# A change to a kernel

A Trainium2 kernel in Tile. Each change is traced through the code before it is run; then its result is given, and at the end why.

## The inputs

From the reference program:

~~~python
D_MODEL = 1024
BATCH = 1
SEQ = 256
DEPTH = 2
N_MEM = 256
N_MIXERS = 2
D_MIX = D_MODEL
ML_HEADS = 4
ML_HEAD_DIM = 192
ML_WIDTH = ML_HEADS * ML_HEAD_DIM
ML_CHUNK = 64
RG_WIDTH = 768
RG_BLOCKS = 8
RG_BLOCK_DIM = RG_WIDTH // RG_BLOCKS
RG_CONV = 4
RG_C = 8.0
XA_HEADS = 4
XA_HEAD_DIM = 64
XA_WIDTH = XA_HEADS * XA_HEAD_DIM
PEER_HEADS = 8
PEER_KEYS = 128
PEER_EXPERTS = PEER_KEYS * PEER_KEYS
PEER_HALF = 128
PEER_QDIM = 2 * PEER_HALF
PEER_TOPK = 16
PEER_TOK_BLOCK = 128
DN_ALPHA = (2 * DEPTH) ** 0.25
DN_BETA = (8 * DEPTH) ** -0.25
LN_EPS = 1e-5
N_A = (DEPTH + 1) // 2
N_B = DEPTH // 2
ML_IN = 4 * ML_WIDTH + 2 * ML_HEADS + XA_WIDTH
RG_IN = 2 * RG_WIDTH + XA_WIDTH
N_MIXERS_2 = 4
D_FF = 2816
EPS = 1e-6
S5_GROUP = 16
S5_GROUPS = D_MODEL // S5_GROUP
S5_STATE = 64
DT_MIN = 1e-3
DT_MAX = 1e-1
CONV_W = 31
GM_CHUNK = 128
GM_E = 2 * D_MODEL
GM_HEADS = 8
HEAD_DIM = 64
AT_HEADS = D_MODEL // HEAD_DIM
PATTERNS = ((128, 1), (512, 4), (2048, 16))
BLOCK = 128
def setup_inputs(seed=0):
    out = dict(first_inputs(seed))
    for name, value in second_inputs(seed + 1).items():
        if name != "x":
            out[name + "_2"] = value
    return out
def setup_inputs(seed=0):
    import zlib
    import numpy as np
    out = dict(_drawn_inputs(seed))
    spreads = {}
    factors = {'mlstm_norm_g': 8.0,
     'rglru_conv_b': 5.814,
     'rglru_b_a': 43.955,
     'rglru_b_x': 24.697,
     'peer_w_q': 5.595,
     'peer_subkeys': 5.583,
     'peer_u': 6.181,
     'peer_v': 5.592,
     's5_a_re_2': 200.0,
     's5_b_glu_2': 8.0,
     'cv_b_in_2': 8.0,
     'cv_dw_b_2': 5.117,
     'cv_ln_b_2': 8.0,
     'cv_b_out_2': 6.207,
     's5_a_im_2': 26.712,
     's5_log_dt_2': 28.576,
     's5_b_re_2': 37.168,
     's5_b_im_2': 36.848,
     's5_c_re_2': 37.264,
     's5_c_im_2': 37.32}
    for name, (base, spread) in spreads.items():
        noise = np.random.default_rng([zlib.crc32(name.encode()), seed]).standard_normal(out[name].shape)
        drawn = base * np.exp(spread * noise) if base else spread * noise
        out[name] = __import__('jax').numpy.asarray(drawn.astype(out[name].dtype))
    for name, factor in factors.items():
        out[name] = (out[name] * factor).astype(out[name].dtype)
    return out
~~~

## The kernel

This version passes the check below. Parts that the changes do not touch are left out, as marked.

~~~python
import math
from contextlib import ExitStack, contextmanager
import concourse.bass as bass
import concourse.tile as tile
from concourse import mybir
from concourse._compat import with_exitstack
from concourse.masks import make_identity
F32 = mybir.dt.float32
F32R = mybir.dt.float32r
I32 = mybir.dt.int32
U32 = mybir.dt.uint32
F16 = mybir.dt.float16
AF = mybir.ActivationFunctionType
ALU = mybir.AluOpType
AX = mybir.AxisListType
PSUM = bass.MemoryType.PSUM
DRAM = bass.MemoryType.DRAM
NOSYNC = mybir.DependencyInfo(mybir.DependencyClass.NoSync, mybir.DependencyReason.DATA)
P = 128
S = 256
D = 1024
ALPHA = 4.0 ** 0.25
NEG = -3.0e38
# ... lines 24 to 30 stand in the diff
LATE = (3, 4)
LOOK = 39
TAIL = (9, 1)
PARTS = (2,) * 40
S5Q = "sync"
S5P = "sync"
S5G = 4
S5U = (1, 3)
MAGIC = 12582912.0
TWO_PI = 2.0 * math.pi
C1 = 6.28125
C2 = 1.93500518798828125e-3
C3 = TWO_PI - C1 - C2
STAGES = ("m0", "p0", "m1", "p1", "f00", "s5", "f01", "f10", "cv", "f11")
class K:
    def __init__(self, ctx, tc, a):
        self.ctx, self.tc, self.nc, self.a = ctx, tc, tc.nc, a
        pool = lambda name, bufs, **kw: ctx.enter_context(tc.tile_pool(name=name, bufs=bufs, **kw))
        self.const = pool("const", 1)
        self.ring = pool("ring", 3)
        self.act = pool("act", 1)
        self.res = pool("res", 4)
        self.sm = pool("sm", 6)
        self.ps = pool("ps", 1, space=PSUM)
# ... lines 55 to 58 left out
        self.iota = self.const.tile([P, P], F32, name="iota")
        nc.gpsimd.iota(self.iota, pattern=[[1, P]], base=0, channel_multiplier=0,
# ... lines 61 to 66 left out
        self.iota4 = self.const.tile([P, P, 4], F16, name="iota4")
        nc.vector.tensor_copy(self.iota4, self.iota[:, :, None].to_broadcast([P, P, 4]))
    @contextmanager
    def in_order(self, on=True, last=None, only=None):
        block = self.nc.cur_bb.bb
        start = len(block.instructions)
        yield
        last = {} if last is None else last
        only = only and [getattr(self.nc, e).engine for e in only]
        for i in block.instructions[start:] if on else ():
            if only and i.engine not in only:
                continue
            if i.engine in last:
                self.tc.add_manual_dep(i, last[i.engine].name, NOSYNC, reason="in_order")
            last[i.engine] = i
    def acc(self, name="acc"):
        return self.ps.tile([P, 512], F32, tag="acc", name=name, bufs=4)
    def mmb(self, name="mmb"):
        return self.ps.tile([P, 512], F32, tag="mm", name=name, bufs=2)
    def trb(self, name="trb"):
        return self.ps.tile([P, 512], F32, tag="tr", name=name, bufs=2)
    def unit(self, src):
        nc = self.nc
        n = src.shape[2]
        k = src.shape[1]
        raw = self.ring.tile([P, 2048], F32, tag="raw", name="raw")
        rv = raw[:, : k * n].rearrange("p (k n) -> p k n", k=k)
        nc.sync.dma_start(rv, src)
        return self.split(rv, k, n)
    def split(self, rv, k, n):
        nc = self.nc
        h = self.ring.tile([P, 2048], F32R, tag="wh", name="wh")[:, : k * n].rearrange("p (k n) -> p k n", k=k)
        low = self.ring.tile([P, 2048], F32R, tag="wl", name="wl")[:, : k * n].rearrange("p (k n) -> p k n", k=k)
        self.since += 1
        with ExitStack() as st:
            if self.since in LATE:
                for ins in self.mark:
                    st.enter_context(self.tc.issue_after(ins))
            parts = PARTS[self.since - 1] if self.since <= len(PARTS) else 1
            for n0 in range(0, k, k // parts):
                ks = slice(n0, n0 + k // parts)
                self.split_to(h[:, ks], low[:, ks], rv[:, ks])
        return h, low
    def set_mark(self):
        ins = self.nc.cur_bb.bb.instructions
        engines = (self.nc.scalar.engine, self.nc.vector.engine)
        self.mark = [next(i for i in reversed(ins) if i.engine == e) for e in engines]
        self.since = 0
    def cols_folded(self, w, c0, n=256):
        return self.unit(w[:, c0:c0 + n].rearrange("(p k) c -> p k c", k=8))
# ... lines 117 to 129 left out
    def feat(self, out, w, f0, f1, x):
        for k in range(8):
            self.mm3(out, w[0][:, k, f0:f1], w[1][:, k, f0:f1], x[0][:, k, :], x[1][:, k, :], k == 0, k == 7)
    def tok(self, out, w, c0, c1, x, t):
        ts = slice(t * P, (t + 1) * P)
        for k in range(8):
            self.mm3(out, x[0][:, k, ts], x[1][:, k, ts], w[0][:, k, c0:c1], w[1][:, k, c0:c1], k == 0, k == 7)
    def proj(self, w, x, bias=None):
        banks = [[self.acc() for _ in range(2)] for _ in range(2)]
# ... lines 139 to 143 left out
        def part(u, t):
            wh, wl = units[u]
            ts = slice(t * P, (t + 1) * P)
            for kk in range(2):
                k = 2 * u + kk
                for hf in range(2):
                    cs = slice(hf * 512, hf * 512 + 512)
                    self.mm3(banks[t][hf], x[0][:, k, ts], x[1][:, k, ts], wh[:, kk, cs], wl[:, kk, cs],
                             k == 0 and not bias, k == 7)
        units = [self.rows(w, 0)]
        for t in range(2):
            part(0, t)
        units += [self.rows(w, u * 256) for u in range(1, 4)]
# ... lines 157 to 160 left out
    def feat_unit(self, w, x):
        ps = self.mmb()
        for f in range(2):
            self.feat(ps[:, f * S:(f + 1) * S], w, f * P, (f + 1) * P, x)
        return ps
    def feat_heads(self, ws, x, pool, tag="hd"):
        tm = []
        for t in range(2):
            ps = self.mmb()
            tmp = pool.tile([P, 2, S], F32, name="hd", tag=tag, bufs=2)
            for n, w in enumerate(ws):
                self.tok(ps[:, n * S:(n + 1) * S], w, 0, S, x, t)
                self.nc.scalar.activation(tmp[:, n], ps[:, n * S:(n + 1) * S], AF.Copy)
            tm.append(tmp)
        out = []
        for n in range(len(ws)):
            pt = self.trb()
            for t in range(2):
                for f in range(2):
                    self.nc.tensor.transpose(pt[:, f * S + t * P:f * S + (t + 1) * P], tm[t][:, n, f * P:(f + 1) * P], self.ident)
            out.append(pt)
        return out
    def split_to(self, h, low, src):
        self.nc.scalar.activation(h, src, AF.Copy)
        self.nc.vector.tensor_tensor(low, src, h.bitcast(F32), ALU.subtract)
    def tsplit(self, src, x, t, c0=0, n=8, fold=False):
        nc = self.nc
        ts = slice(t * P, (t + 1) * P)
        for g in range(0, n, 4):
            m = min(4, n - g)
            pt = self.trb()
            for c in range(m):
                col = self.folded(src, g + c) if fold else src[:, (g + c) * P:(g + c + 1) * P]
# ... lines 194 to 197 left out
    def folded(src, j):
        return src.rearrange("p (c j) -> p j c", j=8)[:, j]
# ... lines 200 to 213 left out
    def moments(self, src, width, mv):
        nc = self.nc
        n = len(src)
        st = self.sm.tile([P, n, 6], F32, tag="bnst", name="bnst")
        for j, s in enumerate(src):
            nc.vector.bn_stats(st[:, j, :], s)
        nc.vector.bn_aggr(mv, st)
    def residual_ln(self, x, banks, g, b, nxt):
        nc = self.nc
        new = []
        for t in range(2):
            v = self.res.tile([P, D], F32, tag="v", name="v", bufs=2)
            st = self.sm.tile([P, 2, 6], F32, tag="bnst2", name="bnst2")
            for hf in range(2):
                cs = slice(hf * 512, hf * 512 + 512)
                nc.vector.scalar_tensor_tensor(v[:, cs], x[t][:, cs], ALPHA, banks[t][hf], op0=ALU.mult, op1=ALU.add)
# ... lines 230 to 234 left out
            for hf in range(2):
                cs = slice(hf * 512, hf * 512 + 512)
                nc.vector.tensor_scalar(o[:, cs], v[:, cs], mv[:, 0:1], r, op0=ALU.subtract, op1=ALU.mult)
                nc.vector.tensor_tensor(o[:, cs], o[:, cs], g[:, cs], ALU.mult)
                nc.vector.tensor_tensor(o[:, cs], o[:, cs], b[:, cs], ALU.add)
            new.append(o)
# ... lines 241 to 243 left out
    def inv_rms(self, src, junk, half=False):
        nc = self.nc
        ss = self.sm.tile([P, 2], F32, tag="ss", name="ss")
        for j in range(2):
            nc.scalar.activation(junk[:, j * 512:j * 512 + 512], src[j], AF.Square, accum_out=ss[:, j:j + 1])
        v = self.sm.tile([P, 1], F32, tag="var", name="var")
        nc.vector.tensor_tensor(v, ss[:, 0:1], ss[:, 1:2], ALU.add)
        return self.rsqrt(v, 4e-6 if half else 1e-6, (4.0 if half else 1.0) / D)
    def rms_post(self, x, banks, g, half, nxt):
# ... lines 253 to 255 left out
        for t in range(2):
# ... lines 257 to 259 left out
            for hf in range(2):
                cs = slice(hf * 512, hf * 512 + 512)
                nc.vector.tensor_tensor(tmp[:, cs], banks[t][hf], g[:, cs], ALU.mult)
            for hf in range(2):
                cs = slice(hf * 512, hf * 512 + 512)
                nc.vector.scalar_tensor_tensor(o[:, cs], tmp[:, cs], r, x[t][:, cs], op0=ALU.mult, op1=ALU.add)
            new.append(o)
# ... lines 267 to 273 left out
    def memory_kv(self, pool, i):
# ... lines 275 to 284 left out
        ps = self.mmb()
        for f in range(2):
            self.feat(ps[:, f * S:(f + 1) * S], w, f * P, (f + 1) * P, mt)
        nc.scalar.activation(kx, ps.rearrange("p (f s) -> p f s", f=2), AF.Copy)
        w = self.cols(self.a["xattn_w_kv"][i], 256)
        ps = self.mmb()
        for t in range(2):
            self.tok(ps[:, t * S:(t + 1) * S], w, 0, 256, mt, t)
        nc.scalar.activation(vx, ps.rearrange("p (f s) -> p f s", f=2), AF.Copy)
        return kx, vx
    def cross_attention(self, pool, kv, xq, cat):
        nc = self.nc
        kx, vx = kv
        for hp in range(2):
            pr = pool.tile([P, 2, 2, S], F32, name="xprob", tag="xprob", bufs=1)
            for j in range(2):
# ... lines 301 to 305 left out
                nc.vector.tensor_reduce(mx, ps.rearrange("p (t s) -> p t s", t=2), AX.X, ALU.max, negate=True)
# ... lines 307 to 311 left out
                nc.vector.tensor_tensor(pr[:, :, j, :], pr[:, :, j, :], sm[:, :, None].to_broadcast([P, 2, S]), ALU.mult)
            for j in range(2):
# ... lines 314 to 323 left out
                r = slice(j * 64, j * 64 + 64)
                self.split_to(cat[0][r, 6 + hp, :], cat[1][r, 6 + hp, :], po[r, :S])
    def softplus_neg(self, pool, out, x, rows, n, tag):
        nc = self.nc
        mk = lambda nm: pool.tile([rows, n], F32, name=tag + nm, tag=tag + nm, bufs=1)
        e, u, l, m = mk("e"), mk("u"), mk("l"), mk("m")
        nc.vector.scalar_tensor_tensor(e, x, -1.0, x, op0=ALU.mult, op1=ALU.max)
        nc.scalar.activation(e, e, AF.Exp, scale=-1.0)
        nc.vector.tensor_scalar(u, e, 1.0, None, op0=ALU.add)
        nc.scalar.activation(l, u, AF.Ln)
        nc.vector.tensor_scalar(u, u, 1.0, None, op0=ALU.subtract)
        nc.vector.tensor_scalar(m, u, 0.0, None, op0=ALU.is_equal)
        nc.vector.tensor_tensor(u, u, m, ALU.add)
# ... lines 337 to 340 left out
        nc.vector.tensor_tensor(u, u, m, ALU.add)
        nc.vector.tensor_scalar(m, x, -1.0, 0.0, op0=ALU.mult, op1=ALU.max)
        nc.vector.tensor_tensor(out, u, m, ALU.add)
    def mlstm(self, x, xt, nxt, i=0):
        nc, a = self.nc, self.a
        W = a["mlstm_w_in"]
        with ExitStack() as st:
# ... lines 348 to 357 left out
            for t in range(2):
                pg = self.acc("pg")
                self.tok(pg[:, :8], (wgh, wgl), 0, 8, xt, t)
                nc.vector.tensor_tensor(gt[:, t, :], pg[:, :8], bg, ALU.add)
# ... lines 362 to 375 left out
            nc.vector.tensor_tensor_scan(B, one, lf, 0.0, op0=ALU.mult, op1=ALU.add)
            c = pool.tile([4, S], F32, name="c")
            nc.vector.tensor_tensor(c, gr[:, 0, :], B, ALU.subtract)
# ... lines 379 to 381 left out
            nc.vector.tensor_tensor(em, B, M, ALU.add)
# ... lines 383 to 386 left out
            for t in range(2):
                for j, r in enumerate((c, em)):
# ... lines 389 to 391 left out
            sel = pool.tile([4, 4, P], F32, name="sel")
            nc.vector.tensor_copy(sel, self.ident[:4, :4, None].to_broadcast([4, 4, P]))
            Wt = outer.tile([P, 4, 384], F32, name="Wt")
            for hp in range(2):
                pb = self.acc("pb")
                for j in range(2):
                    h = 2 * hp + j
                    nc.tensor.matmul(pb[:, j * S:(j + 1) * S], sel[:, h, :], nM, start=True, stop=True)
                    nc.vector.tensor_scalar(Wt[:, h, :256], pb[:, j * S:(j + 1) * S], cc[:, 0, 0, h:h + 1], 0.0,
                                            op0=ALU.add, op1=ALU.min)
                    nc.vector.tensor_scalar(Wt[:, h, 256:], pb[:, j * S + P:(j + 1) * S], cc[:, 1, 0, h:h + 1], 0.0,
                                            op0=ALU.add, op1=ALU.min)
            nc.scalar.activation(Wt, Wt, AF.Exp)
            for c0 in (0, 256):
                nc.gpsimd.affine_select(out=Wt[:, :, c0:c0 + P], in_=Wt[:, :, c0:c0 + P], pattern=[[0, 4], [1, P]],
                                        compare_op=ALU.is_ge, fill=0.0, base=0, channel_multiplier=-1)
            gates.close()
            pool = outer
            qT = pool.tile([P, 6, S], F32, name="qT")
            kT = pool.tile([P, 6, S], F32, name="kT")
            for dst, c0, sc in ((qT, 0, 1.0), (kT, 768, 192.0 ** -0.5)):
                for u in range(3):
                    w = self.cols(W, c0 + u * 256)
                    ps = self.mmb()
                    for f in range(2):
                        self.feat(ps[:, f * S:(f + 1) * S], w, f * P, (f + 1) * P, xt)
                    nc.scalar.activation(dst[:, 2 * u:2 * u + 2, :], ps.rearrange("p (f s) -> p f s", f=2), AF.Copy, scale=sc)
            pieces = (((0, 0, 128), (1, 0, 64)), ((1, 64, 128), (2, 0, 128)),
                      ((3, 0, 128), (4, 0, 64)), ((4, 64, 128), (5, 0, 128)))
            for h in range(4):
                ps = self.acc("pS")
                for n, (tl, p0, p1) in enumerate(pieces[h]):
                    nc.tensor.matmul(ps[:, :256], kT[p0:p1, tl, :P], qT[p0:p1, tl, :], start=n == 0, stop=n == 1)
                for n, (tl, p0, p1) in enumerate(pieces[h]):
                    nc.tensor.matmul(ps[:, 256:384], kT[p0:p1, tl, P:], qT[p0:p1, tl, P:], start=n == 0, stop=n == 1)
# ... lines 427 to 429 left out
            for h in range(4):
                w = self.cols(W, 1536 + h * 192, 192)
                ps = self.mmb()
                for t in range(2):
                    self.tok(ps[:, t * S:t * S + 192], w, 0, 192, xt, t)
                nc.scalar.activation(v[:, :, h, :192], ps.rearrange("p (t s) -> p t s", t=2)[:, :, :192], AF.Copy)
            xq = pool.tile([P, 2, S], F32, name="xq")
            w = self.cols(W, 3080)
            ps = self.mmb()
            for f in range(2):
                self.feat(ps[:, f * S:(f + 1) * S], w, f * P, (f + 1) * P, xt)
            nc.scalar.activation(xq, ps.rearrange("p (f s) -> p f s", f=2), AF.Copy, scale=0.125)
# ... lines 442 to 445 left out
            for u in range(3):
                w = self.cols(W, 2304 + u * 256)
                ps = self.mmb()
                for t in range(2):
                    self.tok(ps[:, t * S:(t + 1) * S], w, 0, 256, xt, t)
                nc.scalar.activation(sg[:, :, u * 256:(u + 1) * 256], ps.rearrange("p (t s) -> p t s", t=2), AF.Sigmoid)
            nc.vector.tensor_tensor(sg, sg, ng[:, None, :].to_broadcast([P, 2, 768]), ALU.mult)
            for t in range(2):
# ... lines 454 to 456 left out
                for hp in range(2):
                    ps = self.acc("num")
                    nps.append(ps)
# ... lines 460 to 477 left out
                for h in range(4):
                    nc.vector.tensor_scalar(hm[:, h * 192:(h + 1) * 192], nps[h // 2][:, (h % 2) * S:(h % 2) * S + 192],
                                            mv[:, h, 0:1], r[:, h:h + 1], op0=ALU.subtract, op1=ALU.mult)
# ... lines 481 to 487 left out
    def rglru(self, x, xt, nxt, i=1):
        nc, a = self.nc, self.a
        W = a["rglru_w_in"]
        with ExitStack() as st:
# ... lines 492 to 494 left out
            for j, nm in enumerate(("rglru_conv_b", "rglru_b_a", "rglru_b_x", "rglru_lam")):
# ... lines 496 to 511 left out
            for g in range(8):
                lo, hi = g * 96, g * 96 + 96
                for it in range(lo // P, (hi - 1) // P + 1):
                    for ot in range(lo // P, (hi - 1) // P + 1):
                        if (it, ot) not in pairs:
                            pairs.append((it, ot))
# ... lines 518 to 526 left out
            heads = self.feat_heads([self.cols(W, 768 + n * 256) for n in range(2)], xt, pool)
            for u in range(3):
                ps = heads[u] if u < 2 else self.feat_unit(self.cols(W, 768 + u * 256), xt)
                nc.scalar.activation(xr[:, 2 * u:2 * u + 2, 4:], ps.rearrange("p (f s) -> p f s", f=2), AF.Copy)
            w = self.cols(W, 1536)
            ps = self.mmb()
            for f in range(2):
                self.feat(ps[:, f * S:(f + 1) * S], w, f * P, (f + 1) * P, xt)
            nc.scalar.activation(xq, ps.rearrange("p (f s) -> p f s", f=2), AF.Copy, scale=0.125)
            xc = pool.tile([P, 6, S], F32, name="xc")
            for c in range(6):
                nc.vector.tensor_scalar(xc[:, c, :], xr[:, c, 4:S + 4], col[:, 18 + c:19 + c], col[:, 24 + c:25 + c],
                                        op0=ALU.mult, op1=ALU.add)
                for k in range(3):
                    nc.vector.scalar_tensor_tensor(xc[:, c, :], xr[:, c, 1 + k:S + 1 + k], col[:, 6 * k + c:6 * k + c + 1],
                                                   xc[:, c, :], op0=ALU.mult, op1=ALU.add)
            r = pool.tile([P, 6, S], F32, name="r")
            ig = pool.tile([P, 6, S], F32, name="ig")
            for nm, dst, b0 in (("rglru_w_a", r, 30), ("rglru_w_x", ig, 36)):
                for ot in range(6):
                    ps = self.acc("pgate")
                    src = [n for n, p in enumerate(pairs) if p[1] == ot]
                    for j, n in enumerate(src):
                        nc.tensor.matmul(ps[:, :S], wb[nm][:, n, :], xc[:, pairs[n][0], :], start=j == 0, stop=j == len(src) - 1)
# ... lines 551 to 558 left out
            nc.vector.scalar_tensor_tensor(r, xc, 1.0, r, op0=ALU.add, op1=ALU.mult)
            nc.scalar.activation(r, r, AF.Sqrt, scale=-1.0)
            nc.vector.tensor_tensor(r, r, ig, ALU.mult)
            for c in range(6):
                nc.vector.tensor_tensor_scan(hh[:, c, :], aa[:, c, :], r[:, c, :], 0.0, op0=ALU.mult, op1=ALU.add)
# ... lines 564 to 566 left out
            for u in range(3):
                w = self.cols(W, u * 256)
                ps = self.mmb()
                for f in range(2):
                    self.feat(ps[:, f * S:(f + 1) * S], w, f * P, (f + 1) * P, xt)
                nc.scalar.activation(gg[:, 2 * u:2 * u + 2, :], ps.rearrange("p (f s) -> p f s", f=2), AF.Gelu)
            kv = self.memory_kv(outer, i)
            cat = self.acts("cat", outer)
            self.cross_attention(pool, kv, xq, cat)
            for u in range(3):
                us = slice(2 * u, 2 * u + 2)
                nc.vector.tensor_tensor(gg[:, us, :], gg[:, us, :], hh[:, us, :], ALU.mult)
                self.split_to(cat[0][:, us, :], cat[1][:, us, :], gg[:, us, :])
            g = self.bcast(a["ln1_g"][i])
            b = self.bcast(a["ln1_b"][i])
# ... lines 582 to 594 stand in the diff
        with ExitStack() as st:
            top = st.enter_context(tc.tile_pool(name="peer", bufs=1))
            look = ExitStack()
            lpool = look.enter_context(tc.tile_pool(name="look", bufs=1, side="right"))
            gd = self.dram.tile([P, 16, P, 16], F32, name=f"gd{i}")
            ad = self.dram.tile([P, LOOK - KEEP - HOLD, 2, S], F32, name=f"ad{i}")
            sel = [lpool.tile([P, S], F16, name=f"sel{j}") for j in range(4)]
            u, v = a["peer_u"][i], a["peer_v"][i]
            acts, ust, vst, gt = {}, {}, {}, {}
            blocks = lambda q: q >= LOOK or q in BLK
            slots, order = {}, {}
            def pair(nm, q):
                if slots:
                    return slots["u"][0] if (nm, q) == ("v", 63) else slots[nm][q % 2]
                return [self.ring.tile([P, 2048], F32R, tag=t, name=nm + t) for t in ("wh", "wl")]
            def take_slots(q, n):
                tile_of = lambda tag, dt=F32R: self.ring.tile([P, 2048], dt, tag=tag, name="s" + tag)
                flat = lambda p: [w.rearrange("p k c n -> p (k c n)") if len(w.shape) == 4 else w.rearrange("p k n -> p (k n)") for w in p]
                slots["u"] = {n % 2: flat(ust[n][1:3]), 1 - n % 2: [tile_of("wh"), tile_of("wl")]}
                slots["v"] = {q % 2: flat(vst[q][:2]), 1 - q % 2: [tile_of("raw"), tile_of("raw")]}
                slots["r"] = tile_of("raw", F32)
            def u_load(q):
                raw = slots["r"] if slots else self.ring.tile([P, 2048], F32, tag="raw", name="raw")
                rows = u[q * 256:q * 256 + 256, :]
                if blocks(q):
                    rv = raw.rearrange("p (b c) -> p b c", b=8)
                    src = rows.rearrange("(b e) (i c) -> i e b c", b=8, i=4)
                    for n in range(4):
                        nc.sync.dma_start(rv[32 * n:32 * n + 32], src[n])
                else:
                    raw = raw.rearrange("p (k n) -> p k n", k=2)
                    nc.sync.dma_start(raw, rows.rearrange("(k p) c -> p k c", p=P))
                ust[q] = raw
            def u_trans(q, s):
# ... lines 629 to 631 left out
                raw, uh, ul = ust[q][:3]
                k, g = divmod(s, 2)
                if blocks(q):
                    if slots:
                        if s == 0:
                            t = [top.tile([P, 8, P], F32, name="ut", tag="ut", bufs=2) for _ in range(2)]
                            for k in range(2):
                                nc.vector.transpose(out=t[k].rearrange("p j (g e) -> p g j e", g=4),
                                                    in_=raw[:, k * 1024:(k + 1) * 1024].rearrange("p (g e j) -> p g j e", g=4, j=8))
                            for k in range(2):
                                self.split_to(uh[:, k], ul[:, k], t[k])
                    elif s < 2:
                        t = top.tile([P, 8, P], F32, name="ut", tag="ut", bufs=2)
                        nc.vector.transpose(out=t.rearrange("p j (g e) -> p g j e", g=4),
                                            in_=raw[:, s * 1024:(s + 1) * 1024].rearrange("p (g e j) -> p g j e", g=4, j=8))
# ... lines 647 to 649 left out
                    if s == 3:
                        ust[q] = (raw, uh, ul)
                    return
                pt = self.acc() if s in UTA else self.trb()
                for c in range(4):
                    nc.tensor.transpose(pt[:, c * P:(c + 1) * P], self.folded(raw[:, k], 4 * g + c), self.ident)
                self.split_to(uh[:, k, 4 * g:4 * g + 4, :], ul[:, k, 4 * g:4 * g + 4, :], pt.rearrange("p (c n) -> p c n", c=4))
            def u_mm(q, s):
                raw, uh, ul = ust[q][:3]
                k, g = divmod(s, 2)
                if s == 0:
                    ust[q] = (raw, uh, ul, self.mmb("pP"))
                ps = ust[q][3]
                for c in range(4 * g, 4 * g + 4):
                    self.mm3(ps[:, k * S:(k + 1) * S], uh[:, k, c, :], ul[:, k, c, :], xt[0][:, c, :], xt[1][:, c, :],
# ... lines 665 to 682 left out
            def v_load(q):
# ... lines 684 to 687 left out
                if q > LOOK - KEEP:
                    vst[q] = [self.res.tile([P, 1, D], F32, tag="v", name="vraw", bufs=2) for _ in range(2)]
                else:
                    vst[q] = [self.ring.tile([P, 2048], F32, tag="raw", name="raw").rearrange("p (k n) -> p k n", k=2)]
                for k, raw in enumerate(vst[q]):
                    nc.sync.dma_start(raw, rows[:, k:k + raw.shape[1]])
# ... lines 694 to 696 left out
            def v_prep(q):
# ... lines 698 to 703 left out
                for k, raw in enumerate(vst[q]):
                    n = raw.shape[1]
                    self.split_to(vh[:, k:k + n], vl[:, k:k + n], raw)
                c = acts.pop(q)
# ... lines 708 to 713 left out
            def v_mm(q, s):
                vh, vl, ch, cl = vst[q]
                k, t = divmod(s, 2)
                ts = slice(t * P, (t + 1) * P)
                for hf in range(2):
                    cs = slice(hf * 512, hf * 512 + 512)
                    self.mm3(banks[t][hf], ch[:, k, ts], cl[:, k, ts], vh[:, k, cs], vl[:, k, cs],
                             q == 0 and k == 0, q == 63 and k == 1)
            def ahead():
                u_load(0)
                for s in range(4):
                    u_trans(0, s)
                n = 0
                for q in range(LOOK):
                    while n < min(q + depth[0], LOOK):
                        n += 1
                        u_load(n)
                    for s in range(4):
                        u_trans(q + 1, s)
                        u_mm(q, s)
                        yield
            depth = [DEP[0]]
            gen = ahead()
            with tc.tile_pool(name="route", bufs=1) as pool:
                with self.in_order(bool(IOR), None, IOR):
                    self.route(pool, xt, i, sel, gen)
            with tc.tile_pool(name="build", bufs=1) as pool:
                depth[0] = DEP[1]
                with self.in_order(bool(IOB), None, IOB):
                    self.build_gates(pool, sel, gd, gen)
            for _ in gen:
                pass
            dense = st.enter_context(tc.tile_pool(name="dense", bufs=1))
            un = LOOK
            banks = [[self.acc("py") for _ in range(2)] for _ in range(2)]
            released = False
            g_load(0)
            v_load(0)
            v_load(1)
            v_prep(0)
            for q in range(64):
                fresh = un < 64 and un - q <= KEEP
                if q == LOOK - KEEP:
                    take_slots(q, un)
                    u_load(un + 1)
                with self.in_order(fresh, order):
# ... lines 760 to 781 left out
            b = self.bcast(a["ln2_b"][i])
            nxt.load()
            return self.residual_ln(x, banks, g, b, nxt)
    def route(self, pool, xt, i, sel, gen):
        nc, a = self.nc, self.a
        sk = pool.tile([P, 2, P], F32, name="sk")
        nc.sync.dma_start(sk, a["peer_subkeys"][i].rearrange("h k c -> k h c"))
        skT = pool.tile([P, 2, P], F32, name="skT")
        pt = self.trb()
        for h in range(2):
            nc.tensor.transpose(pt[:, h * P:(h + 1) * P], sk[:, h, :], self.ident)
        nc.vector.tensor_copy(skT, pt[:, :2 * P].rearrange("p (h k) -> p h k", h=2))
        mk = lambda nm, shp, dt=F32: pool.tile(shp, dt, name=nm, tag=nm, bufs=1)
        sv = [mk(f"sv{t}", [P, 8, 2, 16]) for t in range(2)]
        si = [mk(f"si{t}", [P, 8, 2, 16], U32) for t in range(2)]
# ... lines 797 to 855 stand in the diff
            nc.vector.tensor_tensor(gw, fv[t], fv[t][:, :, 0:1].to_broadcast([P, 8, 16]), ALU.subtract)
            nc.scalar.activation(gw, gw, AF.Exp)
            gs = self.sm.tile([P, 8], F32, tag="gs", name="gs")
            nc.vector.tensor_reduce(gs, gw, AX.X, ALU.add)
            nc.vector.reciprocal(gs, gs)
            nc.vector.tensor_tensor(gw, gw, gs[:, :, None].to_broadcast([P, 8, 16]), ALU.mult)
            for _ in range(NX[3]):
                next(gen, None)
            pt = self.trb()
            for f in range(2):
                nc.tensor.transpose(pt[:, f * P:(f + 1) * P], ix[t][:, f].rearrange("p h k -> p (h k)"), self.ident)
            nc.tensor.transpose(pt[:, 2 * P:3 * P], gw.rearrange("p h k -> p (h k)"), self.ident)
            for j in range(2):
                nc.vector.tensor_copy(sel[j][:, ts], pt[:, j * P:(j + 1) * P])
            gws = mk("gws", [P, P])
            nc.vector.tensor_scalar(gws, pt[:, 2 * P:3 * P], 2.0 ** 15, None, op0=ALU.mult)
            nc.vector.tensor_copy(sel[2][:, ts], gws)
            nc.vector.tensor_tensor(sel[3][:, ts], gws, sel[2][:, ts], ALU.subtract)
    def build_gates(self, pool, sel, gd, gen):
        nc = self.nc
        stg = {}
        def one_hot(n, oh, js):
            for j in js if n < 32 else ():
                o = pool.tile([P, 2, P, 4], F16, name=f"oh{j}", tag=f"oh{j}", bufs=2)
                sc = sel[j][:, n * 8:n * 8 + 8].rearrange("p (g t) -> p g t", g=2)[:, :, None, :].to_broadcast([P, 2, P, 4])
                if j < 2:
                    nc.vector.tensor_tensor(o, self.iota4[:, None].to_broadcast([P, 2, P, 4]), sc, ALU.is_equal)
                else:
                    nc.vector.tensor_tensor(o, oh[1], sc, ALU.mult)
                oh.append(o)
        def gates(n, oh, g):
# ... lines 887 to 890 left out
            for q in range(4):
                cs = slice(q * P, (q + 1) * P)
# ... lines 893 to 895 left out
            nc.scalar.activation(stg[tb][:, :, c0:c0 + 4].rearrange("p i t -> p t i"),
                                 pg.rearrange("p (t i) -> p t i", t=4), AF.Copy, scale=2.0 ** -15)
            if b8 == 1 and g == 1:
                nc.scalar.dma_start(gd[:, tb], stg.pop(tb))
        oh, coming = [], []
        one_hot(0, oh, range(4))
        for n in range(32):
            for g in range(2):
                one_hot(n + 1, coming, (2 * g, 2 * g + 1))
                next(gen, None)
                gates(n, oh, g)
            oh, coming = coming, []
    def ffn(self, x, xt, nxt, l, n, filler=()):
        nc, a = self.nc, self.a
        filler = iter(filler)
        w1, w3, w2 = a["ffn_w1"][l, n], a["ffn_w3"][l, n], a["ffn_w2"][l, n]
        with ExitStack() as st:
# ... lines 913 to 915 left out
            banks = [[self.acc("py") for _ in range(2)] for _ in range(2)]
            pend = []
            def down(e, t):
                gh, gl, w, k, first, last = e
                ts = slice(t * P, (t + 1) * P)
                for hf in range(2):
                    cs = slice(hf * 512, hf * 512 + 512)
# ... lines 923 to 930 left out
            def up_tokens(wa, wb, w):
                es = [(*slot(f), w, f, f == 0, False) for f in range(2)]
                gs = []
                for t in range(2):
                    ps = self.mmb("pf")
                    self.tok(ps[:, :S], wa, 0, S, xt, t)
                    self.tok(ps[:, S:], wb, 0, S, xt, t)
                    gs.append(gated(ps[:, :S], ps[:, S:], "fs"))
                def turn():
                    for f in range(2):
# ... lines 941 to 944 left out
                        pend.append(es[f])
                return turn
            for j in range(11):
# ... lines 948 to 951 left out
                else:
                    raw = self.ring.tile([P, 2048], F32, tag="raw", name="raw").rearrange("p (k n) -> p k n", k=2)
                    nc.sync.dma_start(raw, w2[j * 256:, :].rearrange("(k p) c -> p k c", p=P))
                    w = [pool.tile([P, 2, D], F32R, name=nm, bufs=1) for nm in ("fwh", "fwl")]
                    self.split_to(w[0], w[1], raw)
# ... lines 957 to 959 left out
                for f in range(2):
                    ps = self.mmb("pf")
                    self.feat(ps[:, :S], wa, f * P, (f + 1) * P, xt)
                    self.feat(ps[:, S:], wb, f * P, (f + 1) * P, xt)
# ... lines 964 to 970 left out
                    for _ in range(NX[4]):
                        next(filler, None)
# ... lines 973 to 975 left out
                    pend.append((gh, gl, w, f, False, j == 10 and f == 1))
# ... lines 977 to 980 left out
    def turns(self, pool, out, x, n, add, tag):
# ... lines 982 to 984 left out
        if add:
            nc.vector.tensor_scalar(out, x, add, None, op0=ALU.add)
            y = out
        nc.vector.tensor_scalar(k, y, MAGIC, MAGIC, op0=ALU.add, op1=ALU.subtract)
        nc.vector.tensor_tensor(out, y, k, ALU.subtract)
    @staticmethod
    def s5_views(p):
        out, o = [], 0
        for n in (128, 128, 64, 64, 160, 160, 128):
            if o == p[0].shape[1]:
                p, o = p[1:], 0
            out.append(p[0][:, o:o + 4 * n].rearrange("p (t q) -> p t q", t=4))
            o += 4 * n
        return out[0:2], out[4:6], out[6], out[2], out[3]
    def s5_prepare(self):
# ... lines 1000 to 1003 left out
        with ExitStack() as st:
# ... lines 1005 to 1008 left out
            M, A, SB = ALU.mult, ALU.add, ALU.subtract
# ... lines 1010 to 1014 left out
            nc.vector.tensor_copy(rows[:, 2, :].rearrange("p (g q) -> p g q", g=2), ld[:, :, None].to_broadcast([32, 2, 64]))
# ... lines 1016 to 1075 left out
            nc.vector.tensor_scalar(hi.bitcast(U32), w1.bitcast(U32), 0xFFFFF000, None, op0=ALU.bitwise_and)
            tt(lo, w1, hi, SB)
            pts = T("s5pts", (P, 16))
            nc.vector.tensor_copy(pts[:, :8], self.iota[:, :8])
            nc.vector.tensor_scalar(pts[:, 8:], self.iota[:, :8], 8.0, None, op0=M)
            ag, ag2, agk = T("s5ag", (P, 32, 16), "w0"), T("s5ag2", (P, 32, 16), "w1"), T("s5agk", (P, 32, 16), "w2")
            pb = pts[:, None, :].to_broadcast([P, 32, 16])
            tt(ag, pb, hi[:, :, None].to_broadcast([P, 32, 16]), M)
            nc.vector.tensor_scalar(agk, ag, MAGIC, MAGIC, op0=A, op1=SB)
            tt(ag, ag, agk, SB)
            tt(ag2, pb, lo[:, :, None].to_broadcast([P, 32, 16]), M)
# ... lines 1087 to 1095 left out
            yield
# ... lines 1097 to 1099 left out
            fb = [f[:, :, None].to_broadcast([P, 32, 16]) for f in (fr, fi)]
# ... lines 1101 to 1103 left out
            for ct, nm in zip(C, ("s5_c_re", "s5_c_im")):
                yield
                craw = T("s5craw", (P, 8, 2, 64), "big")
                src = a[nm].rearrange("(m g) h p -> (g h) m p", g=8)
                for d in range(2):
                    nc.sync.dma_start(craw[:, :, d, :], src)
# ... lines 1110 to 1120 left out
            yield
            WT = (T("s5wtr", (P, 4, 16)), T("s5wti", (P, 4, 16)))
            for m in range(8):
                yield
                ts = slice(4 * m, 4 * m + 4)
                xw, ow, tz, ct, sn_ = self.s5_views([p])
                ov = [o.rearrange("p t (k g h) -> p t k g h", k=5, g=2) for o in ow]
                for k in range(4):
                    if k:
                        lb = [x[:, ts, None].to_broadcast([P, 4, 16]) for x in L[k]]
                        cmul(WT, lb, [x[:, ts, :] for x in BB], (P, 4, 16), "s5cm4")
                        yield
# ... lines 1133 to 1135 left out
                    for j in range(2):
                        for g in range(2):
                            gs = slice(64 * g, 64 * g + 64)
                            nc.scalar.activation(z[j][gs, :, 3 - k, g, :], w[j][gs], AF.Copy)
                for k in range(5):
                    if k:
                        lb = [x[:, ts, None].to_broadcast([P, 4, 16]) for x in L[k]]
                        cmul(WT, lb, [x[:, ts, :] for x in C], (P, 4, 16), "s5cm4")
                        yield
# ... lines 1145 to 1147 left out
                    for j in range(2):
                        for g in range(2):
                            gs = slice(64 * g, 64 * g + 64)
                            nc.scalar.activation(ov[j][gs, :, k, g, :], w[j][gs], AF.Copy, scale=-1.0 if j else 1.0)
                yield
                for j in range(2):
# ... lines 1154 to 1156 left out
                    nc.scalar.activation(xw[j], pt.rearrange("p (t q) -> p t q", t=4), AF.Copy)
                yield
                pk_ = self.mmb("pK")
# ... lines 1160 to 1164 left out
                for k in range(4):
                    nc.scalar.activation(tz[32 * k:32 * k + 32, :, 32 * k:], kv[:, :, :P - 32 * k], AF.Copy)
                cb, sb_ = ct.rearrange("p t (x y) -> p t x y", x=8), sn_.rearrange("p t (x y) -> p t x y", x=8)
                lo_ = lambda x: x[:, ts, None, :8].to_broadcast([P, 4, 8, 8])
                hi_ = lambda x: x[:, ts, 8:, None].to_broadcast([P, 4, 8, 8])
# ... lines 1170 to 1178 left out
    def s5(self, x, xt, nxt, l=0):
        nc, a = self.nc, self.a
        with ExitStack() as st:
# ... lines 1182 to 1195 left out
            wk = scan.enter_context(self.tc.tile_pool(name="s5scan", bufs=1))
# ... lines 1197 to 1201 left out
            def turn(dst, src, d):
                for t in range(4):
                    dma(d[:, :, :, t, :].rearrange("m k i c -> i m k c"), src[32 * t:32 * t + 32])
                dma(dst, d.rearrange("m k i t c -> (k i) m t c"))
            def u_in(u, ps):
                ms = slice(2 * u, 2 * u + 2)
                nc.scalar.activation(uT[:, ms], ps.rearrange("p (f c k) -> p f k c", f=2, k=4), AF.Copy)
# ... lines 1209 to 1215 left out
            def scan_m(m):
# ... lines 1217 to 1223 left out
                nc.scalar.activation(mg[:, :, 1:], self.s5m4[:, 4 * m:4 * m + 4, None].to_broadcast([P, 4, 63]), AF.Copy)
                xv = px.rearrange("p (j t c) -> p j t c", j=2, t=4)
                cb = ct[:, None].to_broadcast([P, 2, 4, 64])
                sb_ = sn[:, None].to_broadcast([P, 2, 4, 64])
                mk = lambda nm: wk.tile([P, 2, 4, 64], F32, name=nm, tag=nm, bufs=2)
                ca, sa = mk("s5ca"), mk("s5sa")
                tt(ca, xv, cb, ALU.mult)
                tt(sa, xv, sb_, ALU.mult)
                tt(ca[:, 0], ca[:, 0], sa[:, 1], ALU.add)
                tt(ca[:, 1], ca[:, 1], sa[:, 0], ALU.subtract)
# ... lines 1234 to 1274 left out
            heads = self.feat_heads([self.cols(a["s5_w_in"], n * 256) for n in range(2)], xt, wk, "s5ca")
# ... lines 1276 to 1309 left out
    def conv(self, x, xt, nxt, l=1):
        nc, a = self.nc, self.a
        with ExitStack() as st:
# ... lines 1313 to 1365 left out
            pm = self.acc("pmean")
# ... lines 1367 to 1385 left out
        self.k, self.norm, self.fold, self.xt, self.gain = k, norm, fold, None, None
# ... lines 1387 to 1400 left out
        k.tsplit(x, self.xt, t, fold=self.fold)
# ... lines 1402 to 1409 left out
def body(ctx, tc, a, out, stages=STAGES):
# ... lines 1411 to 1416 left out
    for t in range(2):
        xt = k.res.tile([P, D], F32, tag="x", name="x")
# ... lines 1419 to 1463 left out
    for name, (src, shape) in _VIEWS.items():
# ... lines 1465 to 1472 left out
~~~

## The check

Each version is built for the chip and then run in the instruction-level simulator with its race detector on. The run must end, and the outputs must be finite and agree with the reference within bounds. A version can fail by a data race, a semaphore race, a deadlock, NaN or inf, wrong values, a read of memory that it has not written, or a refusal by the build. The simulator fills memory that was never written with NaN and refuses most reads of bytes that still belong to an earlier tile. Tile gives a tile its slot at its first write; tiles of one tag take their slots in the order in which the code first writes them, while other ready work may be reordered; a deadlock over slots is found when the kernel is built. The race detector takes semaphore waits and drains, with what follows from them, as order. Queue order serves between TensorE's matmuls and transposes, except in the row-tile case below; on another engine it does not order a compute instruction's write after an earlier compute instruction's read, whatever the distance. It also counts as data races, when nothing orders them, two engines on one PSUM bank and 32-partition quadrant, reads included; two matmuls from different row tiles of one tiling mode into one bank and quadrant; and two Pool instructions in which different Q7 cores both read or both write the same 16 partitions, the cores being counted from each operand's start partition. A wait on an engine's compute instruction covers its earlier compute instructions. Most reads of SBUF or PSUM bytes last written under another tensor's name are refused, padding included.

## Change 1, to the kernel above

~~~diff
--- before.py
+++ after.py
@@ -24,7 +24,10 @@
 NPE = 12
 UTA = (1,3)
 DEP = (1, 3)
-IOR = ()
+RATE = (2.,.65,.8)
+SPN = 3
+LPN = 1
+IOR = ("tensor","vector","scalar")
 IOB = ("tensor","vector","scalar","sync")
 BLK = frozenset(range(1,39,2))
 NX = (4, 2, 2, 2, 4)
@@ -582,13 +585,18 @@
             nxt.load()
             banks = self.proj(a["w_out"][i], cat)
             return self.residual_ln(x, banks, g, b, nxt)
-    def top16(self, src, val, idx):
+    def top16(self, *args):
         nc = self.nc
-        nc.vector.max(val[:, 0:8], src)
-        nc.vector.max_index(idx[:, 0:8], val[:, 0:8], src)
-        nc.vector.match_replace(src, val[:, 0:8], src, NEG)
-        nc.vector.max(val[:, 8:16], src)
-        nc.vector.max_index(idx[:, 8:16], val[:, 8:16], src)
+        for src, val, idx in args:
+            nc.vector.max(val[:, 0:8], src)
+        for src, val, idx in args:
+            nc.vector.max_index(idx[:, 0:8], val[:, 0:8], src)
+        for src, val, idx in args:
+            nc.vector.match_replace(src, val[:, 0:8], src, NEG)
+        for src, val, idx in args:
+            nc.vector.max(val[:, 8:16], src)
+        for src, val, idx in args:
+            nc.vector.max_index(idx[:, 8:16], val[:, 8:16], src)
     def peer(self, x, xt, nxt, i):
         nc, a, tc = self.nc, self.a, self.tc
         HOLD, KEEP = 11, 3
@@ -797,59 +805,112 @@
         fv = [mk(f"fv{t}", [P, 8, 16]) for t in range(2)]
         fp = [mk(f"fp{t}", [P, 8, 16], U32) for t in range(2)]
         ix = [mk(f"ix{t}", [P, 2, 8, 16]) for t in range(2)]
-        for h in range(8):
-            if h == 0:
-                heads = self.feat_heads([self.cols_folded(a["peer_w_q"][i], n * 256) for n in range(2)], xt, pool)
-            ps = heads[h] if h < 2 else self.feat_unit(self.cols_folded(a["peer_w_q"][i], h * 256), xt)
+        credit = [0.0]
+        def tick(cost, rate):
+            credit[0] += cost * rate
+            while credit[0] >= 1.0:
+                credit[0] -= 1.0
+                next(gen, None)
+        def weights(h):
+            if h < 8:
+                raw = self.ring.tile([P, 2048], F32, tag="raw", name="raw").rearrange("p (k n) -> p k n", k=8)
+                nc.sync.dma_start(raw, a["peer_w_q"][i][:, h * 256:h * 256 + 256].rearrange("(p k) c -> p k c", k=8))
+                units[h] = raw
+        def project(h):
+            if h >= 8:
+                return
+            yield
+            yield
+            if h >= 2:
+                w = units.pop(h)
+                ps = self.mmb()
+                for f in range(2):
+                    self.feat(ps[:, f * S:(f + 1) * S], w, f * P, (f + 1) * P, xt)
+                    if f == 0:
+                        yield
+                heads[h] = ps
             qT = pool.tile([P, 2, S], F32, name="pq", tag="pq", bufs=2)
-            nc.scalar.activation(qT, ps.rearrange("p (f s) -> p f s", f=2), AF.Copy)
-            next(gen, None)
+            nc.scalar.activation(qT, heads.pop(h).rearrange("p (f s) -> p f s", f=2), AF.Copy)
+            yield
             pss = self.acc("psc")
             for t in range(2):
                 for f in range(2):
                     nc.tensor.matmul(pss[:, (2 * t + f) * P:(2 * t + f + 1) * P], qT[:, f, t * P:(t + 1) * P],
                                      skT[:, f, :], start=True, stop=True)
-            sc = pool.tile([P, 4, P], F32, name="sc", tag="sc", bufs=2)
-            nc.scalar.activation(sc, pss.rearrange("p (f s) -> p f s", f=4), AF.Copy)
+            sc[h] = pool.tile([P, 4, P], F32, name="sc", tag="sc", bufs=2)
+            nc.scalar.activation(sc[h], pss.rearrange("p (f s) -> p f s", f=4), AF.Copy)
+        def candidates(h):
             for t in range(2):
-                for f in range(2):
-                    self.top16(sc[:, 2 * t + f, :], sv[t][:, h, f, :], si[t][:, h, f, :])
+                self.top16(*((sc[h][:, 2 * t + f, :], sv[t][:, h, f, :], si[t][:, h, f, :]) for f in range(2)))
+                yield 2.0
+            cds = []
+            for t in range(2):
                 cd = pool.tile([P, 112], F32, name="cd", tag="cd", bufs=2)
                 for c0, a0, na, nb in ((0, 0, 4, 16), (64, 4, 12, 4)):
                     nc.vector.tensor_tensor(cd[:, c0:c0 + na * nb].rearrange("p (a b) -> p a b", a=na),
                                             sv[t][:, h, 0, a0:a0 + na, None].to_broadcast([P, na, nb]),
                                             sv[t][:, h, 1, None, 0:nb].to_broadcast([P, na, nb]), ALU.add)
-                self.top16(cd, fv[t][:, h, :], fp[t][:, h, :])
-                for _ in range(NX[0] - t):
-                    next(gen, None)
-            if h % 4 == 3:
-                hs = slice(h - 3, h + 1)
-                for t in range(2):
-                    sif = mk("sif", [P, 4, 2, 16], F16)
-                    nc.vector.tensor_copy(sif, si[t][:, hs])
-                    ti = mk("ti", [P, 4, 4, 16], U32)
-                    nc.vector.tensor_scalar(ti[:, 0], fp[t][:, hs], 4, None, op0=ALU.logical_shift_right)
-                    nc.vector.tensor_scalar(ti[:, 1], fp[t][:, hs], 2, None, op0=ALU.logical_shift_right)
-                    nc.vector.tensor_scalar(ti[:, 2], fp[t][:, hs], 15, None, op0=ALU.bitwise_and)
-                    nc.vector.tensor_scalar(ti[:, 3], fp[t][:, hs], 12, None, op0=ALU.bitwise_and)
-                    tf = mk("tf", [P, 4, 4, 16], F16)
-                    nc.vector.tensor_copy(tf, ti)
-                    m = mk("pm", [P, 4, 16], F16)
-                    nc.vector.tensor_scalar(m, tf[:, 0], 4.0, None, op0=ALU.is_ge)
-                    dl = mk("dl", [P, 4, 16], F16)
-                    nc.vector.scalar_tensor_tensor(dl, tf[:, 1], -12.0, tf[:, 0], op0=ALU.add, op1=ALU.subtract)
-                    nc.vector.tensor_tensor(dl, dl, m, ALU.mult)
-                    nc.vector.tensor_tensor(tf[:, 0], tf[:, 0], dl, ALU.add)
-                    nc.vector.tensor_tensor(dl, tf[:, 3], m, ALU.mult)
-                    nc.vector.tensor_tensor(tf[:, 2], tf[:, 2], dl, ALU.subtract)
-                    for f in range(2):
-                        eq = mk("eq", [P, 4, 16, 16], F16)
-                        nc.vector.tensor_tensor(eq, tf[:, 2 * f, :, :, None].to_broadcast([P, 4, 16, 16]),
-                                                self.iota[:, None, None, :16].to_broadcast([P, 4, 16, 16]), ALU.is_equal)
-                        nc.vector.tensor_tensor(eq, eq, sif[:, :, f, None, :].to_broadcast([P, 4, 16, 16]), ALU.mult)
-                        nc.vector.tensor_reduce(ix[t][:, f, hs], eq, AX.X, ALU.add)
-                        for _ in range(NX[1]):
-                            next(gen, None)
+                cds.append((cd, fv[t][:, h, :], fp[t][:, h, :]))
+            yield 0.6
+            self.top16(*cds)
+            yield 2.0
+        def decode(hs):
+            for t in range(2):
+                sif = mk("sif", [P, 4, 2, 16], F16)
+                nc.vector.tensor_copy(sif, si[t][:, hs])
+                ti = mk("ti", [P, 4, 4, 16], U32)
+                nc.vector.tensor_scalar(ti[:, 0], fp[t][:, hs], 4, None, op0=ALU.logical_shift_right)
+                nc.vector.tensor_scalar(ti[:, 1], fp[t][:, hs], 2, None, op0=ALU.logical_shift_right)
+                nc.vector.tensor_scalar(ti[:, 2], fp[t][:, hs], 15, None, op0=ALU.bitwise_and)
+                nc.vector.tensor_scalar(ti[:, 3], fp[t][:, hs], 12, None, op0=ALU.bitwise_and)
+                tf = mk("tf", [P, 4, 4, 16], F16)
+                nc.vector.tensor_copy(tf, ti)
+                yield 1.0
+                m = mk("pm", [P, 4, 16], F16)
+                nc.vector.tensor_scalar(m, tf[:, 0], 4.0, None, op0=ALU.is_ge)
+                dl = mk("dl", [P, 4, 16], F16)
+                nc.vector.scalar_tensor_tensor(dl, tf[:, 1], -12.0, tf[:, 0], op0=ALU.add, op1=ALU.subtract)
+                nc.vector.tensor_tensor(dl, dl, m, ALU.mult)
+                nc.vector.tensor_tensor(tf[:, 0], tf[:, 0], dl, ALU.add)
+                nc.vector.tensor_tensor(dl, tf[:, 3], m, ALU.mult)
+                nc.vector.tensor_tensor(tf[:, 2], tf[:, 2], dl, ALU.subtract)
+                yield 0.8
+                for f in range(2):
+                    eq = mk("eq", [P, 4, 16, 16], F16)
+                    nc.vector.tensor_tensor(eq, tf[:, 2 * f, :, :, None].to_broadcast([P, 4, 16, 16]),
+                                            self.iota[:, None, None, :16].to_broadcast([P, 4, 16, 16]), ALU.is_equal)
+                    yield 1.1
+                    nc.vector.tensor_tensor(eq, eq, sif[:, :, f, None, :].to_broadcast([P, 4, 16, 16]), ALU.mult)
+                    yield 0.6
+                    nc.vector.tensor_reduce(ix[t][:, f, hs], eq, AX.X, ALU.add)
+                    yield 1.1
+        units, sc = {}, {}
+        heads = dict(enumerate(self.feat_heads([self.cols_folded(a["peer_w_q"][i], h * 256) for h in range(2)], xt, pool)))
+        for _ in project(0):
+            tick(1.0, RATE[0])
+        late = iter(())
+        for h in range(8):
+            ahead = project(h + 1)
+            for n, cost in enumerate(candidates(h)):
+                next(ahead, None)
+                if n == LPN:
+                    weights(h + 2)
+                tick(cost, RATE[1])
+                next(ahead, None)
+                if n == SPN and h + 2 in units:
+                    units[h + 2] = self.split(units[h + 2], 8, 256)
+                    tick(2.2, RATE[1])
+                if h >= 4:
+                    d = next(late, None)
+                    if d is not None:
+                        tick(d, RATE[2])
+            for _ in ahead:
+                pass
+            if h == 3:
+                late = decode(slice(0, 4))
+        for late in (late, decode(slice(4, 8))):
+            for cost in late:
+                tick(cost, RATE[2])
         for t in range(2):
             ts = slice(t * P, (t + 1) * P)
             gw = mk(f"gw{t}", [P, 8, 16])
~~~

### Trace

1. The diff, hunk by hunk.
   - Constants: `RATE`, `SPN = 3` and `LPN = 1` are new. `IOR` goes from `()` to tensor, vector and scalar, so `self.in_order(bool(IOR), None, IOR)` around `route` becomes active.
   - `top16` takes several (src, val, idx) triples and interleaves them stage by stage on VectorE.
   - `route`, weights: `weights(h)` takes ring tag `raw`, and `self.split` takes `wh`/`wl`.
   - `route`, generators: `project` uses PSUM tags `mm` and `acc` and SBUF tags `pq` and `sc`. `candidates` uses `cd`. `decode` uses `sif`, `ti`, `tf`, `pm`, `dl` and `eq`.
   - `route`, pacing: `tick` advances `gen` by a credit. `heads` is a dict whose entries 0 and 1 are the two `tr` tiles from `feat_heads`.

2. `top16`. For one triple the stage order is unchanged: max, max_index, match_replace, max, max_index. The pairs given are `sc[h][:, 2*t+f, :]` for f = 0, 1, with separate `sv`/`si` slices, and later two `cd` tiles with separate `fv`/`fp`. Does one triple's `match_replace` touch the other's source? The slices are disjoint, and `cd` has `bufs=2` with exactly two tiles per head. The next head's first `cd` follows both uses in program order. This closes.

3. Ring `raw` (3 slots). With `depth[0] = 1`, `ahead` loads n = q+1 and transposes it during step q, so one raw tile is live. `weights(h+2)` is issued at n = 1 and consumed by `split` at n = 3, which adds one. The peak is two of three. `weights` returns nothing for h+2 = 8 or 9, and `h + 2 in units` guards the split.

4. Ring `wh`/`wl` (3 slots). `ahead` keeps block q and block q+1 live. For a weight, `project(h+1)` is advanced twice per n.
   - n = 0 passes the two bare yields.
   - n = 1 runs `feat` f = 0, then f = 1 and `qT`.
   - n = 2 runs the `psc` matmuls.

   So weight h+1 is spent by n = 1, and weight h+2 is split at n = 3. The count is 2 + 1 = 3, which fits. `feat_heads` uses two before `gen` starts.

5. `mm` (2 banks). `u_mm` holds one `pP` tile for block q and `project` holds one `ps`. In project(2..7) both banks are occupied, and a `pP` for the next block can be wanted between the two `feat` halves. The old `pP` needs readers, and those lie in left-out lines 665 to 682. With two generator streams each holding one at a time, the printed lines show no third holder.

6. `issue_after` and `LATE`. `split` increments `since`. Calls one and two come from `feat_heads` if the mark was set just before, and the third is now the deferred split of h = 2. The edges go to earlier marked instructions, of the stage before, which likely form no cycle with later ones. `PARTS` gives 2 parts of k = 8, a legal division.

7. `tr` (2 banks), beginning of `route`. `trb` is `tag="tr", ..., bufs=2`. The `skT` transpose tile is read by its `tensor_copy` and then is done. `feat_heads` then runs `pt = self.trb()` for n = 0 and n = 1 and returns both, so both slots are held. Their only readers are the activations in project(0) and project(1):
   `nc.scalar.activation(qT, heads.pop(h).rearrange(...), AF.Copy)`.

   Is a third `tr` tile written before the first of those readers?

8. Running `for _ in project(0): tick(1.0, RATE[0])` by hand. project(0) meets `yield` at once, before `qT`. The loop body calls tick(1.0, 2.0), so credit is 2.0 and `next(gen, None)` runs twice. The first of these starts `ahead()` with `u_load(0)` and then `u_trans(0, s)` for s = 0..3. `blocks(0)` is `0 >= 39 or 0 in BLK`. `BLK` is the odd numbers 1 to 37, so it is false. The path is therefore
   `pt = self.acc() if s in UTA else self.trb()`.
   `UTA = (1,3)`, so s = 0 takes `trb()`. This is the third `tr` tile while heads 0 and 1 are both unread. The second bare yield triggers two more generator steps, still before `qT`.

   In the old code the `qT` activation of h = 0 preceded the first `next(gen, None)`. One slot was then free, and head 1 held the other.

9. Could the scheduler lift the reader of head 0 ahead? Dependence alone would allow it, since the activation of head 0 needs only the `feat_heads` transposes. However, `IOR` now names "scalar", and `in_order` runs
   `self.tc.add_manual_dep(i, last[i.engine].name, NOSYNC, reason="in_order")`
   for every scalar, vector and tensor instruction traced in `route`, generator instructions included, because it walks the whole block slice. The ordering is therefore fixed to the code's order on ScalarE.

10. The chain for s = 0 of block 0 follows.
    - (a) The first `nc.tensor.transpose(pt[:, ...], ...)` needs a `tr` slot. It can get one only when head 0's or head 1's tile is released.
    - (b) Head 0's release needs the `qT` activation of project(0).
    - (c) That activation is chained on ScalarE behind earlier scalar instructions. Among them is the one in `self.split_to(uh..., ul..., pt...)`, whose first line is `self.nc.scalar.activation(h, src, AF.Copy)`.
    - (d) That activation reads the `pt` of (a).

    So (a) waits for (b), (b) follows (c) and (d), and (d) waits for (a). Head 1's release comes later still and needs project(1).

    Could left-out lines 629 to 631 break this? They precede `raw, uh, ul = ust[q][:3]`, and the unpack needs `uh` and `ul` to exist, so they set up that entry. The transpose and split below are printed and unconditional for a non-block q. The cycle is closed by printed lines.

11. Remaining places. `acc` has four banks; `u_trans` for s = 1, 3 and `psc` take them one at a time and each is read soon after. `pq` and `sc` have two slots: `sc[h+1]` is written while `sc[h]` is being read, which makes two. `decode(slice(0,4))` reads `si` and `fp` after h = 3 has filled them. The late decode drains before `gw` reads `fv` and the transposes read `ix`. In `for late in (late, decode(...))` the tuple is evaluated before the name is rebound. These close.

12. Weighing. The data flow of the rewritten routing holds, and the ring tags fit exactly. The fault is at the start of `route`: two bare yields in project(0) let `gen` demand a third `tr` bank before head 0 is copied out, and the new scalar order forbids the copy from moving ahead. It does not depend on timing, and it is met while the kernel is being built, before any value could be wrong. The forecast is a slot deadlock.

Verdict before the run: it deadlocks (chance of passing: 5 in 100).

### Result

The version deadlocked.

~~~text
DeadlockException: Deadlock detected!
Tile gb_11439 (needed by I-11440, InstDMACopy from kernel.py::215) is waiting for a slot of tag 'gb' (without tag= or offset=, a tile's tag is its name) of pool 'sm' (bufs=3); all of that tag's slots are held by gb_10498, gb_10500, gb_11437.
Tile trb_1825 (needed by I-1826, InstMatmult from kernel.py::663) is waiting for a slot of tag 'tr' of pool 'ps' (bufs=2); all of that tag's slots are held by trb_1811, trb_1816.
Tile raw_2012 (needed by I-2013, InstDMACopy from kernel.py::817) is waiting for a slot of tag 'raw' (without tag= or offset=, a tile's tag is its name) of pool 'ring' (bufs=3); all of that tag's slots are held by raw_1821, raw_1853, raw_1921.
If the tiles on a line above must be live at the same time, raise bufs= for their tag or give some of them another tag.
  line 1530, in kernel: with tile.TileContext(nc) as tc:
~~~

## Trying a fix

Steps 7 to 10 found it: trb_1811 and trb_1816 are heads 0 and 1, and trb_1825 is block 0's first transpose tile. The two bare yields must follow only for heads in weight units. The raw_2012 and gb_11439 waits likely only queue behind this.

~~~diff
--- before.py
+++ after.py
@@ -820,7 +820,7 @@
             if h >= 8:
                 return
-            yield
-            yield
             if h >= 2:
+                yield
+                yield
                 w = units.pop(h)
                 ps = self.mmb()
~~~

The activation of head 0 now precedes the first generator step in ScalarE's fixed order, so one `tr` slot is free. Head 1 is read at n = 0 of the first round. Each lookahead tile is split at once, so one slot suffices meanwhile. Weight units keep their timing, so `raw` and `wh`/`wl` counts stand; project(0) pays two steps instead of six. The unprinted release of `pP` in `mm` is the main remaining risk. Chance of passing: 85 in 100.

The patched version passed the check.

The run bears out the `tr` cycle: with head 0's copy traced before the first tick, the build ends and the check passes, though the patched version was not run on a chip. The patch cures the fault and leaves the `IOR` order whole. Four generator steps that stood inside `project(0)` now come later. "must follow only" is too strong: tracing both copies ahead of the yields would also free the slots. The `gb` reading and the `pP` risk rested on left-out lines.

## Why change 1 failed

The rule comes from `in_order` and `bufs=2`: once ScalarE is held to the code's order, and all slots of a tag are taken, the ScalarE reader that frees one has to be traced before any ScalarE instruction that depends on the tile waiting for that slot. Before the change, head 0's copy preceded the first `next(gen, None)`, and `IOR = ()` put no code order on `route`; either of the two could have kept the cycle open.

On a chip. The build stops while the instructions are being ordered, so no program exists and nothing reaches a chip.

The trace in hindsight. The forecast was right, and steps 8 to 10 decided it. Step 12's "the ring tags fit exactly" is false for `raw`: step 3 itself counts two of three slots in code order.

Step 5 on `mm`, step 4 on `wh`/`wl` and step 6's placing of the mark leaned on left-out lines. The patched version keeps the `weights`/`split` schedule and the `in_order` around `route`, and it passes, so it supports those steps for that arrangement. No second fault showed.

To carry over. When an engine is chained in code order and a change moves a tile's reader on it later, or new writes of that tag ahead of it, count the tag's slots at that point. If all are taken, check that the reader which frees one is traced before any instruction of that engine that depends on the tile waiting for the slot.
